# A change to a kernel

A Trainium2 kernel in Tile. Each change is traced through the code before it is run; then its result is given, and at the end why.

## The inputs

From the reference program:

~~~python
D_MODEL = 1024
BATCH = 1
SEQ = 512
DEPTH = 2
MEM_TOKENS = 256
N_BRANCH = 4
BRANCH_DIM = 512
CONV_DIM = 512
CONV_WIDTH = 3
DSA_HEADS = 8
DSA_HEAD_DIM = 64
IDX_HEADS = 8
IDX_DIM = 64
TOPK_MAX = 256
Q_BLOCK = 128
HG_HEADS = 4
HG_DK = 128
HG_DV = 128
HG_CHUNK = 64
MEM_HEADS = 4
MEM_HEAD_DIM = 128
ROPE_THETA = 500000.0
ROT_DIM = DSA_HEAD_DIM // 4
FFN_DIM = ((8 * D_MODEL // 3 + 255) // 256) * 256
EPS = 1e-6
SPLIT_SIZES = (CONV_DIM, CONV_DIM, CONV_DIM,
               DSA_HEADS * DSA_HEAD_DIM, DSA_HEAD_DIM, DSA_HEAD_DIM,
               IDX_HEADS * IDX_DIM, IDX_DIM, IDX_HEADS,
               HG_HEADS * HG_DK, HG_HEADS * HG_DK, HG_HEADS * HG_DV, HG_HEADS * HG_DV,
               MEM_HEADS * MEM_HEAD_DIM,
               N_BRANCH * D_MODEL)
IN_COLS = sum(SPLIT_SIZES)
kernel_name = 'hybrid_gated_conv_dsa_hgrn2_mem'
_drawn_inputs = setup_inputs
def setup_inputs(seed: int = 0) -> dict:
    key = jax.random.key(seed)
    ks = jax.random.split(key, 20)
    f32 = jnp.float32
    def nrm(k, shape, scale):
        return jax.random.normal(k, shape, f32) * scale
    def gain(k, shape):
        return 1.0 + 0.02 * jax.random.normal(k, shape, f32)
    return {
        'x': nrm(ks[0], (BATCH, SEQ, D_MODEL), 1.0),
        'mem': nrm(ks[1], (BATCH, MEM_TOKENS, D_MODEL), 1.0),
        'positions': jnp.broadcast_to(jnp.arange(SEQ, dtype=jnp.int32), (BATCH, SEQ)),
        'norm_mix': gain(ks[2], (DEPTH, D_MODEL)),
        'w_in': nrm(ks[3], (DEPTH, D_MODEL, IN_COLS), D_MODEL ** -0.5),
        'conv_w': nrm(ks[4], (DEPTH, CONV_WIDTH, CONV_DIM), CONV_WIDTH ** -0.5),
        'dsa_q_norm': gain(ks[5], (DEPTH, DSA_HEAD_DIM)),
        'dsa_k_norm': gain(ks[6], (DEPTH, DSA_HEAD_DIM)),
        'hgrn_lower_bounds': nrm(ks[7], (DEPTH, HG_HEADS * HG_DK), 0.5),
        'hgrn_out_norm': gain(ks[8], (DEPTH, HG_DV)),
        'mem_norm': gain(ks[9], (D_MODEL,)),
        'mem_w_kv': nrm(ks[10], (DEPTH, D_MODEL, 2 * MEM_HEADS * MEM_HEAD_DIM), D_MODEL ** -0.5),
        'mem_q_norm': gain(ks[11], (DEPTH, MEM_HEAD_DIM)),
        'mem_k_norm': gain(ks[12], (DEPTH, MEM_HEAD_DIM)),
        'w_lift': nrm(ks[13], (DEPTH, N_BRANCH, BRANCH_DIM, D_MODEL), BRANCH_DIM ** -0.5),
        'w_out': nrm(ks[14], (DEPTH, D_MODEL, D_MODEL), D_MODEL ** -0.5),
        'norm_ffn': gain(ks[15], (DEPTH, D_MODEL)),
        'ffn_w_up': nrm(ks[16], (DEPTH, D_MODEL, 2 * FFN_DIM), D_MODEL ** -0.5),
        'ffn_w_down': nrm(ks[17], (DEPTH, FFN_DIM, D_MODEL), FFN_DIM ** -0.5),
    }
def setup_inputs(seed=0):
    import zlib
    import numpy as np
    out = dict(_drawn_inputs(seed))
    spreads = {}
    factors = {'dsa_q_norm': 8.0,
     'dsa_k_norm': 8.0,
     'hgrn_lower_bounds': 4.192,
     'hgrn_out_norm': 5.98,
     'mem_norm': 8.0,
     'mem_q_norm': 8.0,
     'mem_k_norm': 8.0,
     'norm_ffn': 2.704}
    for name, (base, spread) in spreads.items():
        noise = np.random.default_rng([zlib.crc32(name.encode()), seed]).standard_normal(out[name].shape)
        drawn = base * np.exp(spread * noise) if base else spread * noise
        out[name] = __import__('jax').numpy.asarray(drawn.astype(out[name].dtype))
    for name, factor in factors.items():
        out[name] = (out[name] * factor).astype(out[name].dtype)
    return out
~~~

## The kernel

This version passes the check below. Parts that the changes do not touch are left out, as marked.

~~~python
import math
from contextlib import ExitStack
from itertools import chain
import numpy as np
import concourse.bass as bass
import concourse.tile as tile
from concourse import mybir
from concourse.masks import make_identity
from concourse._compat import with_exitstack
F32 = mybir.dt.float32
F32R = mybir.dt.float32r
I32 = mybir.dt.int32
U8 = mybir.dt.uint8
AF = mybir.ActivationFunctionType
OP = mybir.AluOpType
AX = mybir.AxisListType
PSUM = bass.MemoryType.PSUM
P = 128
S = 512
NT = S // P
D = 1024
KD = D // P
DEPTH = 2
MEM = 256
HD = 64
ROT = 16
TOPK = 128
CH = 64
NCH = S // CH
FF = 2816
EPS = 1e-6
ROPE_THETA = 500000.0
C_AX, C_AB, C_AC, C_DQ, C_DK, C_IQ, C_IK = 0, 512, 1024, 1536, 2048, 2176, 2688
C_GQ, C_GF, C_GI, C_GG, C_MQ, C_GATE = 2760, 3272, 3784, 4296, 4808, 5320
REPL = -3.0e38
NONC = -2.0e38
OFF = -1.0e30
AHEAD = 3000
EARLY = ["mmbcmmbmmbsccsmmcsssmsccbmb", "mmbmmbmmcbsccsmmcsssmsccbmb"]
MM_BUFS = 3
TR_BUFS = 3
AT_BUFS = 2
HB = 2
HG = ["zzzHHlHlHzzzHHHHll", "zzzHHHHllzzzHHHllH"]
WARM = 14
LOOK = ["0000", "0010"]
N_OPS = 4
W_BUFS, RAW_BUFS, G_BUFS, PT_BUFS, PR_BUFS = 3, 4, 4, 2, 5
MV_BUFS, MP_BUFS = 1, 3
R1, R2 = 6, 3
def pieces(value, bits, count):
    out, rest = [], value
    for _ in range(count):
        e = math.floor(math.log2(rest))
        q = 2.0 ** (e - bits + 1)
        c = math.floor(rest / q) * q
        out.append(c)
        rest -= c
    return out + [float(np.float32(rest))]
@with_exitstack
def hybrid_trunk(ctx: ExitStack, tc: tile.TileContext, x, mem, positions, norm_mix, w_in, conv_w,
# ... lines 62 to 65 left out
    consts = ctx.enter_context(tc.tile_pool(name="consts", bufs=1))
    start = ctx.enter_context(ExitStack())
    state = ctx.enter_context(tc.tile_pool(name="state", bufs=1))
    wpool = ctx.enter_context(tc.tile_pool(name="weights", bufs=2))
    pmm = ctx.enter_context(tc.tile_pool(name="pmm", bufs=MM_BUFS, space=PSUM))
    pat = ctx.enter_context(tc.tile_pool(name="pat", bufs=2, space=PSUM))
    sp = start.enter_context(tc.tile_pool(name="start", bufs=1))
    order = mybir.DependencyInfo(mybir.DependencyClass.NoSync, mybir.DependencyReason.DATA)
# ... lines 74 to 77 left out
    def A(dst, src, func, **kw):
        name = tables.get(func)
        if name is not None and name != table["set"]:
            load = act.preload_act_table_set(name)
            for u in table["users"]:
                tc.add_manual_dep(load.ins, u.name, order, reason="table set")
            table.update(set=name, load=load.ins, users=[])
        i = act.activation(dst, src, func, **kw)
        if name is not None:
            tc.add_manual_dep(i.ins, table["load"].name, order, reason="table set")
            table["users"].append(i.ins)
        return i
    def mm_ps():
        return pmm.tile([P, 512], F32, name="mm")
    def at_ps():
        return pat.tile([P, 512], F32, name="at", bufs=AT_BUFS)
    def tr_ps():
        return pat.tile([P, 512], F32, name="tr", bufs=TR_BUFS)
    def f(ap):
        return ap.bitcast(F32)
    consts.tile([P, 320], U8, name="spacer")
    ident = consts.tile([P, P], F32, name="ident")
    make_identity(nc, ident)
    ones_d = consts.tile([P, 1], F32, name="ones_d")
    dve.memset(ones_d, 1.0 / D)
    ones_h = consts.tile([P, P], F32, name="ones_h")
    dve.memset(ones_h, 1.0 / P)
    eps = consts.tile([P, 1], F32, name="eps")
    dve.memset(eps, EPS)
    half = consts.tile([P, 1], F32, name="half")
    dve.memset(half, -math.log(2.0))
    one = consts.tile([P, 1], F32, name="one")
    dve.memset(one, 1.0)
    neg = consts.tile([P, 1], F32, name="neg")
    dve.memset(neg, NONC)
    causal_bias = consts.tile([P, P], F32, name="causal_bias")
# ... lines 114 to 116 left out
    future = consts.tile([P, P], U8, name="future")
    dve.tensor_scalar(future, causal_bias, 0.0, None, op0=OP.is_lt)
    tri_f = sp.tile([P, P], F32, name="tri_f")
# ... lines 120 to 122 left out
    tri = consts.tile([P, P], U8, name="tri")
    dve.tensor_copy(tri, tri_f)
    ps = tr_ps()
    for _ in range(WARM):
        pe.matmul(ps[:, :P], ones_h, ones_h, start=True, stop=True)
    rows = [sp.tile([P, P], F32, name=f"rows{i}") for i in range(2)]
    n_rows = (40, 38)
    warm = consts.tile([P, 1], F32, name="warm")
    A(warm, one, AF.Exp)
    mem_in = sp.tile([P, 2, D], F32, name="mem_in")
    for lo, src in ((32, mem_norm.rearrange("(c p) -> c p", p=P)),
                    (0, norm_mix.rearrange("l (c p) -> (l c) p", p=P)),
                    (16, norm_ffn.rearrange("l (c p) -> (l c) p", p=P))):
        nc.scalar.dma_start(rows[0][lo:lo + src.shape[0], :], src)
    nc.sync.dma_start(mem_in, mem[0].rearrange("(t p) d -> p t d", p=P))
    prm = [consts.tile([P, n], F32, name=f"prm{i}") for i, n in enumerate(n_rows)]
    def parameters(i):
        ps = tr_ps()
        pe.transpose(ps[:, :n_rows[i]], rows[i][:n_rows[i], :], ident[:n_rows[i], :n_rows[i]])
        A(prm[i], ps[:, :n_rows[i]], AF.Copy)
    parameters(0)
    def col(i):
        return prm[0][:, i:i + 1] if i < 40 else prm[1][:, i - 40:i - 39]
    def g_mix(l, c):
        return col(l * KD + c)
    def g_ffn(l, c):
        return col(16 + l * KD + c)
    def g_mem(c):
        return col(32 + c)
    def g_conv(l, w, c):
        return col(40 + (l * 3 + w) * 4 + c)
    gq_b, gk_b = [], []
    for l in range(DEPTH):
        a = sp.tile([P, HD], F32, name=f"gq_raw{l}")
        nc.gpsimd.dma_start(a, bass.AP(tensor=dsa_q_norm.tensor, offset=dsa_q_norm.offset + l * HD,
                                       ap=[[0, P], [1, HD]]))
        g = consts.tile([P, HD], F32, name=f"gq{l}")
        dve.tensor_scalar(g, a, HD ** -0.5, None, op0=OP.mult)
        gq_b.append(g)
        b = consts.tile([P, HD], F32, name=f"gk{l}")
        nc.gpsimd.dma_start(b, bass.AP(tensor=dsa_k_norm.tensor, offset=dsa_k_norm.offset + l * HD,
                                       ap=[[0, P], [1, HD]]))
        gk_b.append(b)
    for lo, src in ((74, mem_q_norm), (76, mem_k_norm), (40, conv_w.rearrange("l w (c p) -> (l w c) p", p=P)),
                    (64, hgrn_lower_bounds.rearrange("l (c p) -> (l c) p", p=P)), (72, hgrn_out_norm)):
        nc.gpsimd.dma_start(rows[1][lo - 40:lo - 40 + src.shape[0], :], src)
    def rstd(dst, ms, y, a):
        i = A(y, ms, AF.Ln, bias=eps[:, 0:1])
        A(y, y, AF.Exp, scale=-0.5, bias=half[:, 0:1])
        A(a, y, AF.Square, scale=2.0)
        dve.scalar_tensor_tensor(a, ms, EPS, a, op0=OP.add, op1=OP.mult)
        dve.scalar_tensor_tensor(dst, a, 3.0, y, op0=OP.subtract, op1=OP.mult, reverse0=True)
        return i
    def rstd_into(dst, ms, scratch, n):
        return rstd(dst, ms, scratch(n), scratch(n))
    def small(n, name="small", bufs=12):
        return consts.tile([P, 8], F32, name=name, bufs=bufs)[:, :n]
    def sigmoid(dst, z, e):
        A(e, z, AF.Abs)
        A(e, e, AF.Exp, scale=-1.0)
        A(e, e, AF.Ln, bias=one[:, 0:1])
        dve.scalar_tensor_tensor(e, z, 0.0, e, op0=OP.min, op1=OP.subtract)
        A(dst, e, AF.Exp)
    behind = []
    class Chunk:
        def __init__(self, src, kt, n):
            self.kt, self.step = kt, min(kt, 1024 // n)
            self.parts = []
            for k in range(0, kt, self.step):
                e = min(kt, k + self.step)
                m = (e - k) * n
                raw, hi, lo = (wpool.tile([P, 1024], dt, name=nm, bufs=b)[:, :m].rearrange("p (k n) -> p k n", n=n)
                               for nm, dt, b in (("w_raw", F32, RAW_BUFS), ("w_hi", F32R, W_BUFS), ("w_lo", F32R, W_BUFS)))
                if len(src.shape) == 2:
                    nc.sync.dma_start(raw, src[k * P:e * P].rearrange("(k p) n -> p k n", p=P))
                else:
                    for g in range(2):
                        nc.sync.dma_start(raw.rearrange("p k (g c) -> p k g c", g=2)[:, :, g, :], src[:, k:e, g, :])
                with tc.high_priority(offset=AHEAD):
                    i = A(hi, raw, AF.Copy)
                    while behind:
                        tc.add_manual_dep(i.ins, behind.pop().ins.name, order, reason="accumulators first")
                    dve.tensor_sub(lo, raw, f(hi))
                self.parts.append((range(k, e), hi, lo))
        def at(self, k):
            hi, lo = self.parts[k // self.step][1:]
            return hi[:, k % self.step, :], lo[:, k % self.step, :]
        def tile(self, k, j):
            hi, lo = self.at(k)
            return hi[:, j * P:(j + 1) * P], lo[:, j * P:(j + 1) * P]
    def wchunk(src, kt, n):
        return Chunk(src, kt, n)
    def pair(a, k, s=slice(None)):
        return a[0][:, k, s], a[1][:, k, s]
    def features(w, a, js, k0=0, kt=None, pss=None, made=None):
        kt = w.kt if kt is None else kt
        pss = [mm_ps() for _ in js] if pss is None else pss
        for ks, _, _ in w.parts:
            for j, ps in zip(js, pss):
                for k in ks:
                    last = mm3(ps, w.tile(k, j), pair(a, k0 + k), k0 + k == 0, k0 + k == kt - 1)[-1]
            if made is not None:
                made.append(last)
        return pss
    def tokens(w, a, t, ps, k0=0, kt=None):
        kt = w.kt if kt is None else kt
        for k in range(k0, k0 + w.kt):
            mm3(ps, pair(a, k, slice(t * P, (t + 1) * P)), w.at(k - k0), k == 0, k == kt - 1)
    def tokens_wide(ws, a, kt, pss):
        k0 = 0
        for w in ws:
            for ks, _, _ in w.parts:
                for t, ps in enumerate(pss):
                    for k in ks:
                        mm3(ps, pair(a, k0 + k, slice(t * P, (t + 1) * P)), w.at(k), k0 + k == 0, k0 + k == kt - 1)
            k0 += w.kt
    def mm3(ps, a, b, first, last, more=False):
        ah, al = a
        bh, bl = b
        return [pe.matmul(ps, ah, bh, start=first, stop=False, skip_group_check=more),
                pe.matmul(ps, ah, bl, start=False, stop=False, skip_group_check=more),
                pe.matmul(ps, al, bh, start=False, stop=last, skip_group_check=more)]
    x_dram = nc.dram_tensor("x_spill", [P, KD, S], F32, kind="Internal").ap()
    wu_dram = nc.dram_tensor("up_sums", [DEPTH, FF // 512, 4, P, 4, 512], F32, kind="Internal").ap()
    wt_dram = nc.dram_tensor("w_sums", [DEPTH, P, FF // 256, 4, 512], F32, kind="Internal").ap()
    xt_dram = nc.dram_tensor("x_tokens", [P, NT, D], F32, kind="Internal").ap()
    kv_dram = [nc.dram_tensor(f"kv{l}", [P, 4, 2, 2, MEM], F32, kind="Internal").ap() for l in range(DEPTH)]
    def new_h():
        return (state.tile([P, KD, S], F32R, name="h_hi", bufs=1),
                state.tile([P, KD, S], F32R, name="h_lo", bufs=1))
    def h_chunk(h, ssq, c, gain, xs):
        A(h[0][:, c, :], xs, AF.Copy, scale=gain)
        dve.scalar_tensor_tensor(h[1][:, c, :], xs, gain, f(h[0][:, c, :]), op0=OP.mult, op1=OP.subtract)
        if ssq is None:
            return
        if c == 0:
            A(ssq, xs, AF.Square)
        else:
            sq = state.tile([P, S], F32, name="sq", bufs=2)
            A(sq, xs, AF.Square)
            dve.tensor_add(ssq, ssq, sq)
    def new_ssq():
        return state.tile([P, S], F32, name="ssq", bufs=1)
    def scratch512(n):
        return state.tile([P, S], F32, name="sq", bufs=2)[:, :n]
    def column_means(ps, ones, sq, hi, lo, scale=1.0):
        A(hi, sq, AF.Copy, scale=scale)
        dve.scalar_tensor_tensor(lo, sq, scale, f(hi), op0=OP.mult, op1=OP.subtract)
        return [pe.matmul(ps, ones, hi, start=True, stop=False), pe.matmul(ps, ones, lo, start=False, stop=True)]
    norm_mms = []
    def norm_feature(ssq):
        ps = tr_ps()
        norm_mms.extend(column_means(ps, ones_hr, ssq, *(scratch512(S).bitcast(F32R) for _ in range(2)), scale=P / D))
        r = state.tile([P, S], F32, name="rstd", bufs=1)
        rstd(r, ps, scratch512(S), scratch512(S))
        return r
    after_split = []
    def norm_token(ssq):
        ps = tr_ps()
        for t in range(NT):
            pe.matmul(ps[:, t:t + 1], ssq[:, t * P:(t + 1) * P], ones_d, start=True, stop=True)
        r = small(NT, name="rstd_t", bufs=2)
        after_split.append(rstd_into(r, ps[:, :NT], small, NT))
        return r
    def steps(*gens):
        gens = list(gens)
        while gens:
            for g in list(gens):
                if next(g, gens) is gens:
                    gens.remove(g)
    cos2 = consts.tile([P, NT, ROT], F32, name="cos2")
    sin2 = consts.tile([P, NT, ROT], F32, name="sin2")
    pos_i = sp.tile([NT, P], I32, name="pos_i")
    nc.gpsimd.dma_start(pos_i, positions.rearrange("b (c p) -> (b c) p", p=P))
    def rope_tables():
        rp = sp
        pos_f = rp.tile([NT, P], F32, name="pos_f")
        dve.tensor_copy(pos_f, pos_i)
        ps = tr_ps()
        pe.transpose(ps[:, :NT], pos_f, ident[:NT, :NT])
        pos = rp.tile([P, NT], F32, name="pos")
        dve.tensor_copy(pos, ps[:, :NT])
        r = rp.tile([P, NT, ROT // 2], F32, name="r")
# ... lines 306 to 310 left out
        def tt(name):
            return rp.tile([P, NT * ROT // 2], F32, name=name)
        def nearest(dst, src, scale):
            dve.tensor_scalar(dst, src, scale, None, op0=OP.mult)
            dve.tensor_scalar(dst, dst, 1.5 * 2.0 ** 23, None, op0=OP.add)
            dve.tensor_scalar(dst, dst, -1.5 * 2.0 ** 23, None, op0=OP.add)
# ... lines 317 to 325 left out
        for dst, top in ((sn, 9), (cs, 10)):
# ... lines 327 to 342 left out
    mem_r = small(2, name="mem_r", bufs=1)
    mem_sq = sp.tile([P, D], F32, name="mem_sq")
    mt = (sp.tile([P, KD, MEM], F32R, name="mt_hi"), sp.tile([P, KD, MEM], F32R, name="mt_lo"))
    mem_r2, mem_r4 = small(4, name="mem_r2", bufs=1), small(4, name="mem_r4", bufs=1)
    def mem_in_T():
        for c in range(KD):
            ps = tr_ps()
            for t in range(2):
                pe.transpose(ps[:, t * P:(t + 1) * P], mem_in[:, t, c * P:(c + 1) * P], ident)
            i = A(mt[0][:, c, :], ps[:, :MEM], AF.Copy, scale=g_mem(c))
            if c == 2:
                behind.append(i)
            dve.scalar_tensor_tensor(mt[1][:, c, :], ps[:, :MEM], g_mem(c), f(mt[0][:, c, :]),
                                     op0=OP.mult, op1=OP.subtract)
        for t in range(2):
            sq = A(mem_sq, mem_in[:, t, :], AF.Square, scale=D ** -0.5, accum_out=mem_ss[:, t:t + 1])
            tc.add_manual_dep(sq.ins, i.ins.name, order, reason="operands first")
        rstd_into(mem_r, mem_ss, small, 2)
        dve.tensor_copy(mem_r4.rearrange("p (a b) -> p a b", b=2), mem_r[:, :, None].to_broadcast([P, 2, 2]))
        dve.tensor_mul(mem_r2, mem_r4, mem_r4)
    norms = []
    def first_h():
        xin = sp.tile([P, NT, D], F32, name="xin")
# ... lines 366 to 370 left out
        r_b = state.tile([P, S], F32, name="rstd", bufs=1)
# ... lines 372 to 374 left out
        ps = tr_ps()
        for t in range(NT):
            diag = sp.tile([P, P], F32, name="diag", bufs=2)
# ... lines 378 to 381 left out
        xc = sp.tile([P, KD, S], F32, name="xc")
# ... lines 383 to 391 left out
    def mem_kv(l):
        kv = sp.tile([P, 4, 2, 2, MEM], F32R, name="kv", bufs=1)
        for q in range(2):
# ... lines 395 to 397 left out
            for t in range(2):
                ps = mm_ps()[:, :256]
                tokens(w, mt, t, ps)
                ku = sp.tile([P, 2, P], F32, name="ku", bufs=3)
                with tc.high_priority(offset=AHEAD):
                    A(ku.rearrange("p a b -> p (a b)"), ps, AF.Copy)
                for j in range(2):
                    sq = sp.tile([P, P], F32, name="mk_sq", bufs=2)
                    A(sq, ku[:, j, :], AF.Square, scale=P ** -0.5, accum_out=ms[:, 2 * t + j:2 * t + j + 1])
                kus.append(ku)
            dve.tensor_mul(ms, ms, mem_r2)
            rstd_into(r, ms, small, 4)
# ... lines 410 to 413 left out
            for j in range(2):
                ps = tr_ps()[:, :MEM]
                for t in range(2):
                    pe.transpose(ps[:, t * P:(t + 1) * P], kus[t][:, j, :], ident)
                hi, lo = kv[:, 2 * q + j, 0, 0, :], kv[:, 2 * q + j, 0, 1, :]
                A(hi, ps, AF.Copy, scale=col(76 + l))
                dve.scalar_tensor_tensor(lo, ps, col(76 + l), f(hi), op0=OP.mult, op1=OP.subtract)
            nc.scalar.dma_start(kv_dram[l][:, 2 * q:2 * q + 2, 0], f(kv[:, 2 * q:2 * q + 2, 0]))
            yield
        for q in range(2):
            w = wchunk(mem_w_kv[l][:, 512 + q * 256:512 + (q + 1) * 256], KD, 256)
            for t in range(2):
                ps = mm_ps()[:, :256]
                tokens(w, mt, t, ps)
                ps = ps.rearrange("p (h d) -> p h d", d=P)
                hi, lo = (kv[:, 2 * q:2 * q + 2, 1, e, t * P:(t + 1) * P] for e in range(2))
                A(hi, ps, AF.Copy, scale=mem_r[:, t:t + 1])
                dve.scalar_tensor_tensor(lo, ps, mem_r[:, t:t + 1], f(hi), op0=OP.mult, op1=OP.subtract)
# ... lines 432 to 439 left out
    ones_hr = consts.tile([P, P], F32R, name="ones_hr")
    dve.tensor_copy(ones_hr, ones_h)
    H4 = 4
    llb = consts.tile([P, H4], F32, name="llb")
    nllb = consts.tile([P, H4], F32, name="nllb")
    inv = consts.tile([P, H4], F32, name="inv")
# ... lines 446 to 457 left out
    dve.tensor_sub(e1, e1, e0)
    dve.tensor_scalar(mx, e1, 2.0 ** -60, None, op0=OP.max)
    A(mx, mx, AF.Ln)
    dve.tensor_scalar(z0, e1, 0.0, OFF, op0=OP.is_le, op1=OP.mult)
    dve.tensor_add(llb, mx, z0)
    dve.tensor_scalar(nllb, llb, -1.0, None, op0=OP.mult)
    dve.tensor_scalar(inv, e1, -1.0, 1.0, op0=OP.mult, op1=OP.add)
    dve.tensor_scalar(inv, inv, 2.0 ** -60, None, op0=OP.max)
    dve.reciprocal(inv, inv)
    def mixer(l, h, norms, cm):
        mix = cm.enter_context(tc.tile_pool(name="mix", bufs=1, side="right"))
# ... lines 469 to 471 left out
        def new_y():
            return (mix.tile([P, 4, S], F32R, name="y_hi", bufs=2), mix.tile([P, 4, S], F32R, name="y_lo", bufs=2))
        def gate_tile():
            return mix.tile([P, S + 2], F32, name="gate", bufs=G_BUFS)
        def lift(n, y, merged, last=None):
            def gates(m):
                gw = wchunk(w_in[l][:, C_GATE + n * D + m * P:C_GATE + n * D + (m + 2) * P], KD, 256)
                gs = [gate_tile()[:, :S] for _ in range(2)]
                made = first_gates if n == 0 and m == 0 else None
                for g, ps in zip(gs, features(gw, h, (0, 1), made=made)):
                    with tc.high_priority(offset=AHEAD):
                        dve.tensor_mul(g, ps, r_b)
                    sigmoid(g, g, mix.tile([P, S], F32, name="gate_e", bufs=1))
                return gs
# ... lines 486 to 505 left out
        def pool_(name, side="right"):
            return tc.tile_pool(name=name, bufs=1, side=side, reuse_waits="tile")
        def run(*gens):
            gens = list(gens)
            while gens:
                for g in list(gens):
                    if next(g, gens) is gens:
                        gens.remove(g)
        def script(steps, gens):
            for c in steps:
                next(gens[c], None)
            for name, g in gens.items():
                if name != "s":
                    for _ in g:
                        pass
        def weave(main, back, ratio):
            for _ in main:
                for _ in range(ratio):
                    next(back, None)
            for _ in back:
                pass
# ... lines 527 to 557 left out
        def mem_branch(mp, y_m):
            r2 = small(NT, "r2", 1)
            dve.tensor_mul(r2, r_t, r_t)
            for q in range(2):
                w = wchunk(w_in[l][:, C_MQ + q * 256:C_MQ + (q + 1) * 256], KD, 256)
                kvs = []
                for j in range(2):
                    k = mp.tile([P, 2, MEM], F32R, name="mk", bufs=2)
# ... lines 566 to 569 left out
                while norm_mms:
                    tc.add_manual_dep(norm_mms.pop().ins, made[-1].ins.name, order, reason="products first")
                for j, pq in enumerate(pqs):
                    qh = mp.tile([P, S], F32R, name="qg_hi", bufs=2)
                    ql = mp.tile([P, S], F32R, name="qg_lo", bufs=2)
# ... lines 575 to 589 left out
                for j in range(2):
                    hh, rs, k = 2 * q + j, rss[j], kvs[j]
                    v = mp.tile([P, 2, MEM], F32R, name="mv", bufs=MV_BUFS)
                    nc.sync.dma_start(f(v), kv_dram[l][:, hh, 1])
                    for hf in range(2):
# ... lines 595 to 599 left out
                        mx, sm = small(2), small(2)
                        dve.tensor_reduce(mx, ps.rearrange("p (a b) -> p a b", b=MEM), axis=AX.X, op=OP.max,
                                          negate=True)
                        dve.tensor_mul(mx, mx, rs[:, 2 * hf:2 * hf + 2])
                        prs = []
                        for i in range(2):
                            p = mp.tile([P, MEM], F32, name="mprob", bufs=MP_BUFS)
                            A(p, ps[:, i * MEM:(i + 1) * MEM], AF.Exp, bias=mx[:, i:i + 1],
                              scale=rs[:, 2 * hf + i:2 * hf + i + 1], accum_out=sm[:, i:i + 1])
                            prs.append(p)
                        dve.reciprocal(sm, sm)
                        pp = tr_ps()
# ... lines 612 to 615 left out
                        ph, pl = (mp.tile([P, 2, 2 * P], F32R, name=nm, bufs=1) for nm in ("mpt_hi", "mpt_lo"))
# ... lines 617 to 627 left out
        def values(hv):
            ws = [wchunk(w_in[l][k0 * P:(k0 + 4) * P, C_GI:C_GI + 512], 4, 512) for k0 in (0, 4)]
            pss = [mm_ps() for _ in range(MM_BUFS)] + [tr_ps()]
            tokens_wide(ws, h, KD, pss)
            for t, ps in enumerate(pss):
                with tc.high_priority(offset=AHEAD):
                    i = A(hv[:, t, :], ps, AF.Copy, scale=r_t[:, t:t + 1])
                if t < (1 if l else MM_BUFS):
                    behind.append(i)
            yield
        with pool_("dsa") as dp:
            qS = dp.tile([P, 8, S], F32R, name="qS")
            kS = (dp.tile([P, S], F32R, name="k_hi"), dp.tile([P, S], F32R, name="k_lo"))
            (dve if l else pool).memset(f(kS[1][HD:P, :]), 0.0)
            vt = dp.tile([P, NT, HD], F32, name="vt")
            biases = [causal_bias] + [dp.tile([P, (t + 1) * P], F32, name=f"bias{t}") for t in range(1, NT)]
            def dots(ps, q, k, hh, t, n):
                s = slice(t * P, (t + 1) * P)
                return [pe.matmul(ps, q[:, hh, s], k[0][:, :n], start=True, stop=False),
                        pe.matmul(ps, q[:, hh, s], k[1][:, :n], start=False, stop=True)]
            def attend(t, dp2, y_b):
                n = (t + 1) * P
                s = slice(t * P, (t + 1) * P)
                for q in range(2):
                    probs = []
                    for i in range(4):
                        ps = at_ps()[:, :n]
                        two = dots(ps, qS, kS, 4 * q + i, t, n)
                        if t == 0 and q + i // 2:
                            first_dots.extend(two)
                        p = dp2.tile([P, S], F32, name="prob", bufs=PR_BUFS)[:, :n]
                        mx, sm = small(1), small(1)
# ... lines 660 to 663 left out
                        A(p, p, AF.Copy, scale=sm)
                        probs.append(p)
                    pt = dp2.tile([P, NT, S], F32, name="pt", bufs=PT_BUFS)
                    for b in range(t + 1):
# ... lines 668 to 683 left out
            with pool_("idx") as ip:
                iqS = ip.tile([P, 8, S], F32R, name="iqS")
                ikS = (ip.tile([P, S], F32R, name="ik_hi"), ip.tile([P, S], F32R, name="ik_lo"))
                (dve if l else pool).memset(f(ikS[1][HD:P, :]), 0.0)
                iw = ip.tile([P, NT, 8], F32, name="iw")
                def rope(u, heads, t):
                    v = u[:, :, 0:ROT]
                    c = cos2[:, t:t + 1, :].to_broadcast([P, heads, ROT])
                    s = sin2[:, t:t + 1, :].to_broadcast([P, heads, ROT])
                    a = ip.tile([P, 4, ROT], F32, name="rope_a", bufs=2)[:, :heads]
                    b = ip.tile([P, 4, ROT], F32, name="rope_b", bufs=2)[:, :heads]
                    dve.tensor_mul(a, v, c)
                    dve.tensor_mul(b, v, s)
                    hf = ROT // 2
                    dve.tensor_sub(v[:, :, 0:hf], a[:, :, 0:hf], b[:, :, hf:])
                    dve.tensor_add(v[:, :, hf:], a[:, :, hf:], b[:, :, 0:hf])
                def headnorm(u, heads, gain):
                    sq = ip.tile([P, 4, HD], F32, name="hn_sq", bufs=1)[:, :heads]
                    A(sq, u, AF.Square, scale=HD ** -0.5)
                    ms = small(heads)
                    dve.tensor_reduce(ms, sq, axis=AX.X, op=OP.add)
                    r = small(heads)
                    rstd_into(r, ms, small, heads)
                    dve.tensor_mul(u, u, r[:, :, None].to_broadcast([P, heads, HD]))
                    dve.tensor_mul(u, u, gain[:, None, :].to_broadcast([P, heads, HD]))
                def heads_T(dst, h0, u, heads, t):
                    ps = tr_ps()[:, :heads * HD]
                    for i in range(heads // 2):
                        pe.transpose(ps[:, i * P:(i + 1) * P], u[:, i * P:(i + 1) * P], ident)
                    ps = ps.rearrange("p (a b) -> p a b", b=P)
                    s = slice(t * P, (t + 1) * P)
                    for e in range(2):
                        d = dst[:, h0 + e:h0 + heads:2, s]
                        src = ps[e * HD:(e + 1) * HD]
                        A(d[0:HD], src, AF.Copy)
                        dve.tensor_sub(d[HD:P], src, f(d[0:HD]))
                def unit(ps, t, c0, heads):
                    u = ip.tile([P, 4, HD], F32, name="unit", bufs=3)[:, :heads]
                    A(u.rearrange("p a b -> p (a b)"), ps[:, c0:c0 + heads * HD], AF.Copy, scale=r_t[:, t:t + 1])
                    return u
                def twin(ps, t, c0, norm, dst):
                    u = ip.tile([P, 2, HD], F32, name="twin", bufs=2)
                    A(u[:, 0, :], ps[:, c0:c0 + HD], AF.Copy, scale=r_t[:, t:t + 1])
                    if norm:
                        headnorm(u[:, 0:1], 1, gk_b[l])
                    rope(u[:, 0:1], 1, t)
                    dve.tensor_copy(u[:, 1, :], u[:, 0, :])
                    ps = tr_ps()[:, :P]
                    pe.transpose(ps, u.rearrange("p a b -> p (a b)"), ident)
                    s = slice(t * P, (t + 1) * P)
                    A(dst[0][:, s], ps, AF.Copy)
                    dve.tensor_sub(dst[1][0:HD, s], ps[0:HD], f(dst[0][0:HD, s]))
                def iq_part(ps, t, c0, heads, h0):
                    u = unit(ps, t, c0, heads)
                    rope(u, heads, t)
                    heads_T(iqS, h0, u.rearrange("p a b -> p (a b)"), heads, t)
                def c_kv(ps, t):
                    A(vt[:, t, :], ps[:, 64:128], AF.Copy, scale=r_t[:, t:t + 1])
                    twin(ps, t, 0, True, kS)
                    iq_part(ps, t, 128, 2, 0)
                def c_iq(ps, t):
                    iq_part(ps, t, 0, 4, 2)
                def c_last(ps, t):
                    A(iw[:, t, :], ps[:, 192:200], AF.Copy, scale=r8_t[:, t:t + 1])
                    iq_part(ps, t, 0, 2, 6)
                    twin(ps, t, 128, False, ikS)
                def c_q(q):
                    def go(ps, t):
                        u = unit(ps, t, 0, 4)
                        headnorm(u, 4, gq_b[l])
                        rope(u, 4, t)
                        heads_T(qS, 4 * q, u.rearrange("p a b -> p (a b)"), 4, t)
                    return go
                def select(t):
                    n = (t + 1) * P
                    score = ip.tile([P, S], F32, name="score", bufs=1)[:, :n]
                    for hh in range(8):
                        ps = at_ps()[:, :n]
                        dots(ps, iqS, ikS, hh, t, n)
                        rel = ip.tile([P, S], F32, name="rel", bufs=2)[:, :n]
                        A(rel, ps, AF.Relu, scale=HD ** -0.5)
                        if hh == 0:
                            dve.tensor_scalar(score, rel, iw[:, t, 0:1], 0.0, op0=OP.mult, op1=OP.add)
                        else:
                            dve.scalar_tensor_tensor(score, rel, iw[:, t, hh:hh + 1], score, op0=OP.mult,
                                                     op1=OP.add)
                    dve.copy_predicated(score[:, t * P:], future, neg.to_broadcast([P, P]))
                    yield
                    for i in range(TOPK // 8):
                        m8 = ip.tile([P, 8], F32, name="m8", bufs=2)
                        dve.max(m8, score)
                        dve.match_replace(score, m8, score, REPL)
                        if i % 4 == 3:
                            yield
                    dve.tensor_scalar(biases[t], score, REPL, OFF, op0=OP.not_equal, op1=OP.mult)
                def projections():
                    for c0, n, handle in ((C_DK, 256, c_kv), (C_DK + 256, 256, c_iq), (C_DK + 512, 200, c_last),
                                          (C_DQ, 256, c_q(0)), (C_DQ + 256, 256, c_q(1))):
                        w = wchunk(w_in[l][:, c0:c0 + n], KD, n)
                        for t in range(NT):
                            ps = mm_ps()[:, :n]
                            tokens(w, h, t, ps)
                            handle(ps, t)
                        yield
                y_m, y_a = new_y(), new_y()
                with pool_("memat", "left") as mp:
                    sel = chain(select(1), select(2), select(3))
                    script(EARLY[l], {"b": projections(), "c": conv_branch(y_a), "m": mem_branch(mp, y_m), "s": sel})
                mgp = cm.enter_context(pool_("mgp", "left"))
                merged = mgp.tile([P, KD, S], F32, name="merged")
# ... lines 794 to 796 left out
            hv = hvs.enter_context(pool_("hv", "left")).tile([P, NT, 512], F32, name="hv")
            with pool_("att", "left") as dp2:
                first_gates, first_dots = [], []
                weave(chain(values(hv), lift(0, y_a, merged)), chain(*(attend(t, dp2, y_b) for t in range(NT))), R2)
                for i in first_dots:
                    tc.add_manual_dep(i.ins, first_gates[0].ins.name, order, reason="gates first")
        with pool_("hgrn") as hp:
            y_c = new_y()
            chunk_mult = hp.tile([P, NT, P], F32, name="chunk_mult")
# ... lines 806 to 809 left out
            for i in range(2):
                a_i = hp.tile([P, NT, P], F32, name=f"a_intra{i}")
                dve.memset(a_i, 0.0)
                a_buf.append(a_i)
            def c3(ap):
                return ap.rearrange("p (a b) -> p a b", b=CH)
            def tmp(name, bufs=HB):
                return hp.tile([P, S], F32, name=name, bufs=bufs)
            zs = {}
            def logits():
                for q in range(2):
                    for nm, base in (("zf", C_GF), ("zq", C_GQ), ("zg", C_GG)):
                        w = wchunk(w_in[l][:, base + q * 256:base + (q + 1) * 256], KD, 256)
                        for j, ps in enumerate(features(w, h, (0, 1))):
                            z = zs[nm, 2 * q + j] = tmp(nm, 2)
                            with tc.high_priority(offset=AHEAD):
                                dve.tensor_mul(z, ps, r_b)
                        yield
            def head(hh):
# ... lines 829 to 860 left out
                k_mid = hp.tile([P, NT, CH], F32, name="k_mid")
                dve.tensor_add(k_mid, c3(z)[:, 0::2], to_mid[:, :, None].to_broadcast([P, NT, CH]))
                q_mid = hp.tile([P, NT, CH], F32, name="q_mid")
# ... lines 864 to 889 left out
                kst = hp.tile([P, NT - 1, P], F32, name="kst")
                A(kst, pk[:, :(NT - 1) * P].rearrange("p (a b) -> p a b", b=P), AF.Copy)
                st = hp.tile([P, NT - 1, P], F32, name="st")
# ... lines 893 to 917 left out
                else:
                    column_means(pm, ones_hr, osq, *(hp.tile([P, S], F32R, name=nm) for nm in ("osq_hi", "osq_lo")))
# ... lines 920 to 929 left out
        xT = res.tile([P, KD, S], F32, name="xT")
        for c in range(KD):
            nc.sync.dma_start(xT[:, c, :], x_dram[:, c, :])
        with pool_("outp") as op:
            mg = (op.tile([P, KD, S], F32R, name="mg_hi"), op.tile([P, KD, S], F32R, name="mg_lo"))
            def last(m):
                A(mg[0][:, m, :], merged[:, m, :], AF.Copy)
                dve.tensor_sub(mg[1][:, m, :], merged[:, m, :], f(mg[0][:, m, :]))
# ... lines 938 to 943 left out
    def residual(xT, w2d, a, kt, cols, h2, ssq2, gain, turn=None):
        def turned(m):
            ps = tr_ps()
            last_turn[:] = [pe.transpose(ps[:, t * P:(t + 1) * P], xT[:, m, t * P:(t + 1) * P], ident) for t in range(NT)]
            xt = turn.tile([P, NT, P], F32, name="xt", bufs=2)
            A(xt, ps.rearrange("p (a b) -> p a b", b=P), AF.Copy)
            nc.scalar.dma_start(xt_dram[:, :, m * P:(m + 1) * P], xt)
        for m0 in range(0, KD, cols // P):
# ... lines 952 to 955 left out
            for j in range(cols // P):
                m = m0 + j
                dve.tensor_add(xT[:, m, :], xT[:, m, :], pss[j])
                h_chunk(h2, ssq2, m, gain(m), xT[:, m, :])
                if turn is None:
                    nc.scalar.dma_start(x_dram[:, m, :], xT[:, m, :])
                else:
                    turned(m)
    class Pairs:
        def __init__(self, tiles):
            self.tiles = tiles
        def __getitem__(self, at):
            _, k, s = at
            return self.tiles[k // 2][:, k % 2 * 2:k % 2 * 2 + 2, :].rearrange("p a b -> p (a b)")[:, s]
# ... lines 970 to 987 left out
    HALF = S // 2
    A11, A12, A22, S2, S1, S4, S3 = range(7)
    C1, C2 = slice(512, 1024), slice(0, 512)
    def raw_tile(fp, turn=[0]):
        turn[0] += 1
        if turn[0] % 3 == 0:
            return fp.tile([P, 2, 512], F32, name="w_raw7", bufs=2)
        return wpool.tile([P, 1024], F32, name="w_raw", bufs=RAW_BUFS).rearrange("p (k n) -> p k n", n=512)
    def follow(i, earlier):
        for e in earlier:
            tc.add_manual_dep(i.ins, e.ins.name, order, reason="additions first")
    first_split = []
    def follow_all(later, i):
        for e in later:
            tc.add_manual_dep(e.ins, i.ins.name, order, reason="weights first")
    def split(raw, earlier=()):
        n = raw.shape[1]
        hi, lo = (wpool.tile([P, 2, 512], F32R, name=nm, bufs=W_BUFS)[:, :n, :] for nm in ("w_hi", "w_lo"))
        with tc.high_priority(offset=AHEAD):
            two = A(hi, raw, AF.Copy), dve.tensor_sub(lo, raw, f(hi))
            follow(two[1], earlier)
            while first_split:
                for i, e in zip(first_split.pop(), two):
                    follow_all(i, e)
        return [(hi[:, k, :], lo[:, k, :]) for k in range(n)]
    SUM3, SUM1, SUM2, SUM4 = range(4)
    def weight_sums(l, gate):
        last = [gate]
        def move(dst, src, **kw):
            i = nc.gpsimd.dma_start(dst, src, **kw)
            tc.add_manual_dep(i.ins, last[0].ins.name, sync, reason="one by one")
            last[0] = i
        def four(sums, b11, b21, b12, b22):
            t3, t1, t2, t4 = sums
            for dst, one, two in ((t1, b11, b12), (t2, t1, b22), (t4, t2, b21), (t3, b12, b22)):
                for d, x in zip(dst, one):
                    move(d, x)
                for d, x in zip(dst, two):
                    move(d, x, accum_op=OP.add)
        def up_sums(n):
            def block(e, g):
                c = g * FF + n * 512
                b = ffn_w_up[l][e * 512:(e + 1) * 512, c:c + 512].rearrange("(k p) n -> p k n", p=P)
                return b[:, 0:2, :], b[:, 2:4, :]
            four([(wu_dram[l, n, j][:, 0:2, :], wu_dram[l, n, j][:, 2:4, :]) for j in range(4)], *(block(e, g) for g in range(2) for e in range(2)))
        rows = ffn_w_down[l].rearrange("(i e p) n -> p i e n", e=2, p=P)
        def down_sums(*i):
            i = slice(*i)
            four([(wt_dram[l, :, i, j],) for j in range(4)], *((rows[:, i, e, c],) for c in (C1, C2) for e in range(2)))
# ... lines 1037 to 1048 left out
    def operands(fp, g0, g1, plain, n_ops):
        hi, lo = (fp.tile([P, 7, HALF], F32R, name=nm, bufs=n_ops) for nm in ("a_hi", "a_lo"))
# ... lines 1051 to 1056 left out
        def put(o, n, src):
            h_, l_ = (x[:, o:o + n, :].rearrange("p a b -> p (a b)") for x in (hi, lo))
            A(h_, src, AF.Copy)
            dve.tensor_sub(l_, src, f(h_))
# ... lines 1061 to 1071 left out
    def down(fp, w2d, sums, idx, ops, evict, final, turns):
# ... lines 1073 to 1075 left out
        def prod(bank, i, o, b, start, stop, more=False, tiles=(0, 1)):
            hi, lo = ops[i]
            made = []
            for t in tiles:
                s = slice(t * P, (t + 1) * P)
                made += mm3(bank[t], (hi[:, o, s], lo[:, o, s]), b, start, stop, more)
            return made
        def load(*srcs):
            raw = raw_tile(fp)[:, :sum(x.shape[1] for x in srcs), :]
            k = 0
            for x in srcs:
                nc.sync.dma_start(raw[:, k:k + x.shape[1], :], x)
                k += x.shape[1]
            return raw
        rows = w2d.rearrange("(i e p) n -> p i e n", e=2, p=P)
        for i in range(n):
            p1, p2 = split(load(rows[:, idx[i], :, C1]))
            made = prod(ba, i, A11, p1, i == 0, i == n - 1)
            if i == 1:
                for t in turns:
                    tc.add_manual_dep(made[0].ins, t.ins.name, order, reason="turns first")
# ... lines 1097 to 1115 left out
        late = []
# ... lines 1117 to 1131 left out
    def left_sums(fp, h):
        raw = fp.tile([P, NT, D], F32, name="acc").rearrange("p a b -> p (a b)").rearrange("p (k s) -> p k s", s=S)
        adds = [dve.tensor_add(raw[:, k:k + 2, :], f(h[0][:, k:k + 2, :]), f(h[1][:, k:k + 2, :])) for k in range(0, KD, 2)]
# ... lines 1135 to 1138 left out
        hs = [fp.tile([P, 12, HALF], F32R, name=nm) for nm in ("hs_hi", "hs_lo")]
        h1 = [fp.tile([P, 7, HALF], F32R, name=nm, bufs=N_OPS)[:, 0:4, :] for nm in ("a_hi", "a_lo")]
        def put(o, src):
            A(o[0], src, AF.Copy)
            dve.tensor_sub(o[1], src, f(o[0]))
# ... lines 1144 to 1150 left out
    def ffn(l, h, ssq):
        mark = len(after_split)
# ... lines 1153 to 1157 left out
        with tc.tile_pool(name="ffn", bufs=1, reuse_waits="tile") as fp:
            def x_chunk(m):
                xc = fp.tile([P, S], F32, name="fu", bufs=4)
                nc.sync.dma_start(xc, x_dram[:, m, :])
                return xc
            def x_in(t):
                nc.sync.dma_start(acc[:, t:t + 2, :], xt_dram[:, t:t + 2, :])
            hs, h1, adds = left_sums(fp, h)
            where = {A11: lambda x, k: x[0][:, k, :HALF], A12: lambda x, k: x[0][:, 4 + k, :HALF],
                     A22: lambda x, k: x[0][:, 4 + k, HALF:], S2: lambda x, k: x[1][:, k, :],
# ... lines 1168 to 1170 left out
            def product(bank, o, src, first):
                for e in range(2):
                    raw = raw_tile(fp)
                    nc.sync.dma_start(raw, src[:, 2 * e:2 * e + 2, :])
                    w = split(raw)
                    for t, ps in enumerate(bank):
                        for j in range(2):
                            k = 2 * e + j
                            a = [where[o](x, k)[:, t * P:(t + 1) * P] for x in lefts]
                            i = mm3(ps, a, w[j], first and k == 0, k == 3, not first)[0]
                            while t and last_turn:
                                tc.add_manual_dep(i.ins, last_turn.pop().ins.name, order, reason="turns first")
            def up_set(n, between=None, later=None):
                def block(e, g):
                    c = g * FF + n * 512
                    return w_up[e * 512:(e + 1) * 512, c:c + 512].rearrange("(k p) n -> p k n", p=P)
# ... lines 1187 to 1190 left out
                def now():
                    return tc.high_priority(offset=2 * AHEAD)
                copied = []
                def copies(bank, name, bufs):
                    ts = [fp.tile([P, 512], F32, name=name, bufs=bufs) for _ in bank]
                    with now():
                        copied[:] = [A(d, ps, AF.Copy) for d, ps in zip(ts, bank)]
                    return ts
                product(ba, A11, block(0, 0), True)
                g = copies(ba, "fg", 2)
                if n == 0:
                    first_split.append((after_split[mark:] + copied, adds[1:]))
                product(bb, A12, block(1, 0), True)
                with now():
                    for t in range(2):
                        dve.tensor_add(g[t], g[t], bb[t])
                        A(g[t], g[t], AF.Silu, scale=r_t[:, t:t + 1])
                if between is not None:
                    between()
                bc = [at_ps(), at_ps()]
# ... lines 1211 to 1214 left out
                product(ba, S3, sums[SUM3], False)
                with now():
                    for t in range(2):
                        dve.tensor_add(u[t], u[t], ba[t])
                if later is not None:
                    later()
                product(bc, S4, block(1, 1), False)
                with now():
                    for t in range(2):
                        dve.tensor_add(v[t], v[t], bc[t])
                        dve.scalar_tensor_tensor(v[t], v[t], nr_t[:, t:t + 1], g[t], op0=OP.mult, op1=OP.mult)
                product(ba, A22, sums[SUM4], False)
                with now():
                    for t in range(2):
                        z = fp.tile([P, 512], F32, name="fg", bufs=2)
# ... lines 1230 to 1232 left out
            def up_plain(j, bank):
                c = FF // 512 * 512 + j * P
                w = wchunk(w_up.rearrange("(k p) (g c) -> p k g c", p=P, g=2)[:, :, :, c:c + P], KD, 256)
                u = fp.tile([P, NT, P], F32, name="fu", bufs=4)
# ... lines 1237 to 1246 left out
            def turned(us, j, name="fx", bufs=2):
                ps = tr_ps()
                turns.extend(pe.transpose(ps[:, t * P:(t + 1) * P], us[t][:, j * P:(j + 1) * P], ident) for t in range(NT))
                g = fp.tile([P, S], F32, name=name, bufs=bufs)
                A(g, ps, AF.Copy)
                return g
            def pairs_of(us, plain):
                return [operands(fp, *(turned(us, 2 * i + j) for j in range(2)), plain, N_OPS) for i in range(2)]
# ... lines 1255 to 1257 left out
            def new_acc():
                nonlocal acc
                acc = fp.tile([P, NT, D], F32, name="acc")
                if last:
                    x_in(0)
# ... lines 1263 to 1312 left out
_INS = ['x', 'mem', 'positions', 'norm_mix', 'w_in', 'conv_w', 'dsa_q_norm', 'dsa_k_norm',
        'hgrn_lower_bounds', 'hgrn_out_norm', 'mem_norm', 'mem_w_kv', 'mem_q_norm', 'mem_k_norm',
        'w_lift', 'w_out', 'norm_ffn', 'ffn_w_up', 'ffn_w_down']
_OUTS = [((1, 512, 1024), 'float32')]
def kernel(**inputs):
# ... lines 1318 to 1324 left out
    for name in _INS:
        a = _np.ascontiguousarray(inputs[name])
        arrays[f"in_{name}_dram"] = a
        args.append(nc.dram_tensor(f"in_{name}_dram", a.shape, _mybir.dt.from_np(a.dtype), kind="ExternalInput").ap())
    for i, (shape, dtype) in enumerate(_OUTS):
        dt = _mybir.dt.from_np(_np.dtype(dtype))
        args.append(nc.dram_tensor(f"out_{i}_dram", shape, dt, kind="ExternalOutput").ap())
# ... lines 1332 to 1337 left out
~~~

## The check

Each version is built for the chip and then run in the instruction-level simulator with its race detector on. The run must end, and the outputs must be finite and agree with the reference within bounds. A version can fail by a data race, a semaphore race, a deadlock, NaN or inf, wrong values, a read of memory that it has not written, or a refusal by the build. The simulator fills memory that was never written with NaN and refuses most reads of bytes that still belong to an earlier tile. Tile gives a tile its slot at its first write; tiles of one tag take their slots in the order in which the code first writes them, while other ready work may be reordered; a deadlock over slots is found when the kernel is built. The race detector takes semaphore waits and drains, with what follows from them, as order. Queue order serves between TensorE's matmuls and transposes, except in the row-tile case below; on another engine it does not order a compute instruction's write after an earlier compute instruction's read, whatever the distance. It also counts as data races, when nothing orders them, two engines on one PSUM bank and 32-partition quadrant, reads included; two matmuls from different row tiles of one tiling mode into one bank and quadrant; and two Pool instructions in which different Q7 cores both read or both write the same 16 partitions, the cores being counted from each operand's start partition. A wait on an engine's compute instruction covers its earlier compute instructions. Most reads of SBUF or PSUM bytes last written under another tensor's name are refused, padding included.

## Change 1, to the kernel above

~~~diff
--- before.py
+++ after.py
@@ -183,7 +183,7 @@
         A(e, e, AF.Ln, bias=one[:, 0:1])
         dve.scalar_tensor_tensor(e, z, 0.0, e, op0=OP.min, op1=OP.subtract)
         A(dst, e, AF.Exp)
-    behind = []
+    behind, after_hi, after_lo = [], [], []
     class Chunk:
         def __init__(self, src, kt, n):
             self.kt, self.step = kt, min(kt, 1024 // n)
@@ -202,7 +202,10 @@
                     i = A(hi, raw, AF.Copy)
                     while behind:
                         tc.add_manual_dep(i.ins, behind.pop().ins.name, order, reason="accumulators first")
-                    dve.tensor_sub(lo, raw, f(hi))
+                    j = dve.tensor_sub(lo, raw, f(hi))
+                    for late, ahead in ((after_hi, i), (after_lo, j)):
+                        while late:
+                            tc.add_manual_dep(late.pop().ins, ahead.ins.name, order, reason="weights first")
                 self.parts.append((range(k, e), hi, lo))
         def at(self, k):
             hi, lo = self.parts[k // self.step][1:]
@@ -427,8 +430,9 @@
                 tokens(w, mt, t, ps)
                 ps = ps.rearrange("p (h d) -> p h d", d=P)
                 hi, lo = (kv[:, 2 * q:2 * q + 2, 1, e, t * P:(t + 1) * P] for e in range(2))
-                A(hi, ps, AF.Copy, scale=mem_r[:, t:t + 1])
-                dve.scalar_tensor_tensor(lo, ps, mem_r[:, t:t + 1], f(hi), op0=OP.mult, op1=OP.subtract)
+                with tc.high_priority(offset=AHEAD):
+                    A(hi, ps, AF.Copy, scale=mem_r[:, t:t + 1])
+                    dve.scalar_tensor_tensor(lo, ps, mem_r[:, t:t + 1], f(hi), op0=OP.mult, op1=OP.subtract)
             nc.scalar.dma_start(kv_dram[l][:, 2 * q:2 * q + 2, 1], f(kv[:, 2 * q:2 * q + 2, 1]))
             yield
     mem_in_T()
@@ -625,6 +629,7 @@
                         A(y_m[0][:, hh, d], py, AF.Copy)
                         dve.tensor_sub(y_m[1][:, hh, d], py, f(y_m[0][:, hh, d]))
                         yield
+        sel_last = []
         def values(hv):
             ws = [wchunk(w_in[l][k0 * P:(k0 + 4) * P, C_GI:C_GI + 512], 4, 512) for k0 in (0, 4)]
             pss = [mm_ps() for _ in range(MM_BUFS)] + [tr_ps()]
@@ -632,8 +637,12 @@
             for t, ps in enumerate(pss):
                 with tc.high_priority(offset=AHEAD):
                     i = A(hv[:, t, :], ps, AF.Copy, scale=r_t[:, t:t + 1])
-                if t < (1 if l else MM_BUFS):
+                if l and t:
+                    after_hi.append(i)
+                elif t < MM_BUFS:
                     behind.append(i)
+            if l:
+                pass
             yield
         with pool_("dsa") as dp:
             qS = dp.tile([P, 8, S], F32R, name="qS")
@@ -771,7 +780,9 @@
                     yield
                     for i in range(TOPK // 8):
                         m8 = ip.tile([P, 8], F32, name="m8", bufs=2)
-                        dve.max(m8, score)
+                        top = dve.max(m8, score)
+                        if t == NT - 1 and i == TOPK // 8 - 3:
+                            sel_last.append(top)
                         dve.match_replace(score, m8, score, REPL)
                         if i % 4 == 3:
                             yield
@@ -988,9 +999,11 @@
     HALF = S // 2
     A11, A12, A22, S2, S1, S4, S3 = range(7)
     C1, C2 = slice(512, 1024), slice(0, 512)
-    def raw_tile(fp, turn=[0]):
+    def raw_tile(fp, turn=[0, None]):
+        if turn[1] is not fp:
+            turn[:] = 0, fp
         turn[0] += 1
-        if turn[0] % 3 == 0:
+        if turn[0] in (5, 6) or turn[0] > 6 and turn[0] % 3 == 0:
             return fp.tile([P, 2, 512], F32, name="w_raw7", bufs=2)
         return wpool.tile([P, 1024], F32, name="w_raw", bufs=RAW_BUFS).rearrange("p (k n) -> p k n", n=512)
     def follow(i, earlier):
@@ -1006,7 +1019,7 @@
         with tc.high_priority(offset=AHEAD):
             two = A(hi, raw, AF.Copy), dve.tensor_sub(lo, raw, f(hi))
             follow(two[1], earlier)
-            while first_split:
+            if first_split:
                 for i, e in zip(first_split.pop(), two):
                     follow_all(i, e)
         return [(hi[:, k, :], lo[:, k, :]) for k in range(n)]
@@ -1199,7 +1212,7 @@
                 product(ba, A11, block(0, 0), True)
                 g = copies(ba, "fg", 2)
                 if n == 0:
-                    first_split.append((after_split[mark:] + copied, adds[1:]))
+                    first_split.extend((((), adds[2:]), (after_split[mark:] + copied, adds[1:2])))
                 product(bb, A12, block(1, 0), True)
                 with now():
                     for t in range(2):
~~~

### Trace

1. The hunks, in order.
   - `behind, after_hi, after_lo = [], [], []`: two new lists in the enclosing scope.
   - `Chunk.__init__`: the subtraction is named `j`. Instructions in `after_hi` are made to follow the `w_hi` copy, and those in `after_lo` to follow the `w_lo` subtraction, with NoSync edges.
   - `mem_kv`: the evacuation of memory values (tag "mm" into `kv`) gets high priority.
   - `sel_last = []` is added beside `values`.
   - `values`: in layer 1 the copies t=1..3 go to `after_hi`. `if l: pass` is added.
   - `select`: `dve.max` is named `top` and one is kept in `sel_last`.
   - `raw_tile`: the counter restarts per pool, and the choice of turns that use tag `w_raw7` changes.
   - `split`: `while first_split` becomes `if first_split`.
   - `up_set`: one `first_split` entry becomes two.

2. Names in `Chunk.__init__`. `i` and `j` are fresh there. The loop `for late, ahead in ((after_hi, i), (after_lo, j))` overwrites neither `k`, `e`, `hi` nor `lo`, and `self.parts.append((range(k, e), hi, lo))` still sees its own values. The only append printed is `after_hi.append(i)`, and in the printed lines `after_lo` stays empty. The new edges therefore join ACT copies to an ACT copy, where a NoSync edge within one queue suffices.

3. Who fills the lists. In layer 0, `if l and t` is false and `elif t < MM_BUFS` puts t=0,1,2 into `behind`, as the old `t < MM_BUFS` did. In layer 1, t=0 goes to `behind`, as `t < 1` did, and t=1,2,3 go to `after_hi`. The next chunk's first part then has ACT order: `hv` copy 0, the new `w_hi` copy, then `hv` copies 1, 2 and 3.

4. Does that `w_hi` copy need anything freed by `hv` copies 1..3?
   - `values` makes two chunks with kt=4, n=512, step = min(4, 1024 // 512) = 2, so four parts. W_BUFS is 3: parts 0, 1, 2 take three slots and part 3 reuses part 0's.
   - The following part reuses part 1's slot, whose readers are the matmuls of `tokens_wide` for that part into all four `pss`.
   - Those matmuls write banks already held (three "mm", one "tr") and wait for no evacuation. The four banks are all taken before the first product.
   - The new raw tile is the fifth, and RAW_BUFS is 4, so it needs raw 0, freed by that part's copy and subtraction. Neither waits on `hv`.
   - The copy's remaining waits are its DMA and `hv` copy 0. The latter needs the finished products and the memory of `hv`, as before.
   
   No path runs from the `w_hi` copy back to copies 1..3.

5. Could work traced between them close a cycle? `weave` runs `values`, then R2 = 3 steps of `attend`, and then the first step of `lift`. `attend` takes "tr" and "at" banks, and is partly left out. One "tr" bank stays with `pss[3]` until `hv` copy 3. Attention work may wait for it, but the weight copy reads only `raw` and writes `w_hi`, so the wait runs one way.
   - Gate products: `features(gw, h, (0, 1), made=made)` needs two "mm" banks, freed by copies 0 and 1. Copy 1 waits for part 0's `w_hi`, which needs no bank.
   - `first_dots` waits for `first_gates[0]`, which needs those banks, which need the copy. The chain ends at the copy.
   
   `lift` is partly left out. Whichever chunk comes first there, its first part has the same needs.

6. Is there a cycle through activation tables? `A` makes a load wait for earlier users of the old set. If `Copy` belonged to a set, an Exp of `attend` traced between could force copy 1 before a load and the weight copy after it, against the new edge. The `tables` lines are left out. The Trainium skill's page "ScalarE: Activation LUTs" says cheap functions such as copy are present in every set, so `Copy` needs no switch. The kernel's guard `if name is not None` fits functions without a set. This remains a residual doubt; no printed line shows a cycle.

7. Does the reordering lose data order? The `hv` copies and the weight copy touch different tiles. Each `hv[:, t, :]` still follows its products by data dependence, and each reader of `hv` still waits for the copy that wrote the slice it reads. Each "mm" slot is reused only after its own evacuation.

8. `mem_kv`: the two instructions are unchanged in operands. ACT reads PSUM and writes `kv` hi; DVE reads the same bank and `f(hi)`, then writes lo. DVE has one tensor input from PSUM, and `mem_r` is a pointer scalar. Priority picks among ready instructions and cannot pass the data edges on `ps`, `hi` or `mem_r`. `kv` received its slot at the key writes, earlier in code, so no slot is claimed out of turn.

9. `select`: `t == NT - 1 and i == TOPK // 8 - 3` is t=3, i=13. It stores a handle, and no printed line reads `sel_last`. The max and `match_replace` operands are the same. `sel_last` is bound before `select` runs.

10. `raw_tile` by hand. In the first `up_set` call `turn[1]` is not `fp`, so the list becomes `[0, fp]`. Calls 1, 2, 3, 4 give `w_raw`; 5 and 6 give `w_raw7`; 7 and 8 `w_raw`; 9 `w_raw7`; 10 and 11 `w_raw`; 12 `w_raw7`. The list keeps a reference to the pool, so layer 1's pool is a different object and resets again. Both branches give `[P, 2, 512]` F32, 4096 bytes per partition, and `w_raw7` keeps bufs=2, so space does not grow. Calls 5 and 6 hold both `w_raw7` slots, and call 9 needs call 5's, freed by its `split`. That split waits for call 5's DMA and a `w_hi` slot freed by earlier products, so nothing points forward.

11. `first_split`. Before `product(bb, A12, ...)` the list is `[((), adds[2:]), (after_split[mark:] + copied, adds[1:2])]`. `pop()` gives the last entry first.
    - Split 3 (bb, e=0): the Ln of the norm and the `fg` copies follow hi 3, and adds[1] follows lo 3.
    - Split 4 (bb, e=1): nothing follows hi 4; adds[2] and adds[3] follow lo 4.
    
    `adds` has k = 0, 2, 4, 6, four entries, so all of the old `adds[1:]` are covered. `product` makes exactly two splits, so the list is empty afterwards. The pairs sit on ACT with ACT and DVE with DVE, so NoSync fits.

12. The new edge has adds[2:] waiting for lo 4. Does lo 4 need adds[2] or adds[3]?
    - Split 4 takes the fourth w slot of three, hence split 1's. Its readers are the products of `product(ba, A11, block(0, 0), True)`.
    - `where[A11]` is `x[0][:, k, :HALF]` and `where[A12]` is `x[0][:, 4 + k, :HALF]`. The line defining `lefts` is left out, but `S2` reads `x[1]`, so index 0 is evidently `h` itself, not a sum.
    - Those products may also follow `last_turn` transposes, which belong to the earlier residual.
    - raw 4 comes from `w_raw`, freed by splits of the previous phase.
    
    Could it instead need `copied`? Those copies follow hi 3, and split 4 needs only ba's first-half products. Even a wait on the copies would reach split 3, not the adds. The hidden lines of `left_sums` consume the sums; no printed need of split 4 comes from there.

13. Are bytes read before they are written? The sums are only delayed. The `acc` view is still written by each add before its readers through tracked edges, and the raw weight tiles (`w_raw` or `w_raw7`), `w_hi` and `w_lo` are written by the same DMA, copy and subtraction before the products.

14. Weighing. The changes are ordering hints, a handle never used and a different turn pattern. The riskiest new access order is `hv` copies 1..3 behind the next chunk's `w_hi`, where a slot cycle would be a build-time deadlock. It closes on `tokens_wide`, whose part 1 products free the needed slot without any evacuation. The second risk, adds[2:] behind split 4, closes on A11 reading `h`. The forecast is a pass, with the remaining doubt on the left-out `tables`, `attend` and `left_sums` lines.

Verdict before the run: it passes the check (chance of passing: 90 in 100).

### Result

The version passed the check.

## Why change 1 passed

A near version deadlocked:

~~~text
DeadlockException: Deadlock detected!
Tile w_raw_13744 (needed by I-13747, InstDMACopy from kernel.py::197) is waiting for a slot of tag 'w_raw' (without tag= or offset=, a tile's tag is its name) of pool 'weights' (bufs=4); all of that tag's slots are held by w_raw_13428, w_raw_13434, w_raw_13506, w_raw_13738.
If the tiles on a line above must be live at the same time, raise bufs= for their tag or give some of them another tag.
  line 1345, in kernel: with _tile.TileContext(nc, schedule_with_timeline_sim=True) as tc:
~~~

From that version to this one:

~~~diff
--- before.py
+++ after.py
@@ -643,5 +643,5 @@
                     behind.append(i)
             if l:
-                after_lo.extend(sel_last)
+                pass
             yield
         with pool_("dsa") as dp:
~~~

The place that could most easily have broken is the NoSync edges that hold earlier-traced work behind the next chunk's split.

In layer 1, `after_hi.append(i)` puts `hv` copies 1, 2 and 3 behind a later `w_hi` copy. That copy needs its raw data, a `w_hi` slot freed by products, and `hv` copy 0 through `behind`. It needs none of copies 1 to 3, so the order has an end.

`after_lo` is the other list. Here `if l:` holds only `pass`, so the list stays empty and the stored `dve.max` (t=3, i=13) gets no edge.

The near version ran `after_lo.extend(sel_last)`. The last selection then had to wait for a later weight subtraction. That subtraction reads `f(hi)`, and its `hi` waits for `hv` copy 0.

The message shows the stall one step further on. All four `w_raw` slots are held, so the DMA for `w_raw_13744` cannot start.

The message does not name the remaining link back to the selection. It is likely bytes or results that the unfinished selection still held, perhaps the closed `idx` pool's memory under `hv`. The addresses are not printed.

The deciding rule comes from the code and the message: an instruction may not be put behind a split that itself waits for that instruction. Tile found the cycle while building, so that version gave no program.

On a chip. No chip run of this version is shown, and a pass in the simulator leaves that open.

The trace in hindsight. The forecast was right. Step 2 decided the near version's difference by noting that `after_lo` stays empty; steps 4 and 5 followed the edges that remain. Step 4 is false where it says "The four banks are all taken before the first product": a tile gets its slot at its first write, so each bank is taken at its own first product in `tokens_wide`. The order of first writes still leaves no need of copies 1 to 3. Steps 5, 6 and 12 rested on left-out lines of `attend`, `lift`, `tables` and `left_sums`. The pass settles that the build finds no cycle in them. Step 9 treated `sel_last` only as an unused handle and did not test what an edge on it would do.

To carry over. When a change adds NoSync edges that hold earlier-traced work behind a later weight split, follow that split's own waits (raw slot, `hi`, accumulators set ahead of it) and check that none leads back to the delayed instruction. Check also which of the new lists are really filled.
